# A change to a kernel

A Trainium2 kernel in Tile. Each change is traced through the code before it is run; then its result is given, and at the end why.

## The inputs

From the reference program:

~~~python
D_MODEL = 2048
BATCH = 1
SEQ = 512
DEPTH = 2
CHUNK = 64
N_A_LAYERS = DEPTH // 2
N_B_LAYERS = DEPTH - N_A_LAYERS
EPS = 1e-6
A_INNER = 2 * D_MODEL
A_HEADS = 8
A_DV = A_INNER // A_HEADS
A_QK = A_INNER // 2
A_DK = A_QK // A_HEADS
CONV_W = 4
A_COLS = 2 * A_QK + 3 * A_INNER + 2 * A_HEADS
A_V0 = 2 * A_QK
A_O0 = A_V0 + A_INNER
A_Z0 = A_O0 + A_INNER
A_G0 = A_Z0 + A_INNER
B_HEADS = 16
B_DH = D_MODEL // B_HEADS
B_WIDTH = B_HEADS * B_DH
LEFT_CHUNKS = 8
BAND = (LEFT_CHUNKS + 1) * CHUNK
MAX_REL = 128
kernel_name = "yoco_mlstm_chunk_relpos_hybrid"
F32 = jnp.float32
_drawn_inputs = setup_inputs
def setup_inputs(seed: int = 0) -> dict:
    key = jax.random.key(seed)
    ks = jax.random.split(key, 24)
    def nrm(k, shape, fan):
        return jax.random.normal(k, shape, F32) * (fan ** -0.5)
    def small(k, shape, s):
        return jax.random.normal(k, shape, F32) * s
    x = jax.random.normal(ks[0], (BATCH, SEQ, D_MODEL), F32)
    c = jax.random.normal(ks[1], (BATCH, D_MODEL), F32)
    ada_w = 0.5 * nrm(ks[2], (DEPTH, D_MODEL, 3 * D_MODEL), D_MODEL)
    ada_b = small(ks[3], (DEPTH, 3 * D_MODEL), 0.02)
    g_pre = 1.0 + small(ks[4], (DEPTH, D_MODEL), 0.05)
    g_post = 1.0 + small(ks[5], (DEPTH, D_MODEL), 0.05)
    a_w_in = nrm(ks[6], (N_A_LAYERS, D_MODEL, A_COLS), D_MODEL)
    a_conv_w = nrm(ks[7], (N_A_LAYERS, CONV_W, 2 * A_QK), CONV_W)
    a_conv_b = small(ks[8], (N_A_LAYERS, 2 * A_QK), 0.02)
    i_bias = small(ks[9], (N_A_LAYERS, A_HEADS), 0.1)
    f_bias = jnp.linspace(3.0, 6.0, A_HEADS, dtype=F32)[None, :] + small(ks[10], (N_A_LAYERS, A_HEADS), 0.1)
    a_gate_b = jnp.concatenate([i_bias, f_bias], axis=-1)
    a_g_head = 1.0 + small(ks[11], (N_A_LAYERS, A_INNER), 0.05)
    a_w_out = nrm(ks[12], (N_A_LAYERS, A_INNER, D_MODEL), A_INNER)
    kv_ada_w = 0.5 * nrm(ks[13], (D_MODEL, 2 * D_MODEL), D_MODEL)
    kv_ada_b = small(ks[14], (2 * D_MODEL,), 0.02)
    kv_g = 1.0 + small(ks[15], (D_MODEL,), 0.05)
    kv_w = nrm(ks[16], (D_MODEL, 2 * B_WIDTH), D_MODEL)
    b_w_in = nrm(ks[17], (N_B_LAYERS, D_MODEL, 2 * B_WIDTH), D_MODEL)
    b_rel = small(ks[18], (N_B_LAYERS, B_HEADS, 2 * MAX_REL + 1), 0.5)
    b_w_out = nrm(ks[19], (N_B_LAYERS, B_WIDTH, D_MODEL), B_WIDTH)
    return {"x": x, "c": c, "ada_w": ada_w, "ada_b": ada_b, "g_pre": g_pre, "g_post": g_post,
            "a_w_in": a_w_in, "a_conv_w": a_conv_w, "a_conv_b": a_conv_b, "a_gate_b": a_gate_b,
            "a_g_head": a_g_head, "a_w_out": a_w_out, "kv_ada_w": kv_ada_w, "kv_ada_b": kv_ada_b,
            "kv_g": kv_g, "kv_w": kv_w, "b_w_in": b_w_in, "b_rel": b_rel, "b_w_out": b_w_out}
def setup_inputs(seed=0):
    import zlib
    import numpy as np
    out = dict(_drawn_inputs(seed))
    spreads = {}
    factors = {'a_conv_b': 8.0, 'a_g_head': 3.719, 'kv_ada_b': 3.282, 'kv_g': 5.639}
    for name, (base, spread) in spreads.items():
        noise = np.random.default_rng([zlib.crc32(name.encode()), seed]).standard_normal(out[name].shape)
        drawn = base * np.exp(spread * noise) if base else spread * noise
        out[name] = __import__('jax').numpy.asarray(drawn.astype(out[name].dtype))
    for name, factor in factors.items():
        out[name] = (out[name] * factor).astype(out[name].dtype)
    return out
~~~

## The kernel

This version passes the check below. Parts that the changes do not touch are left out, as marked.

~~~python
from contextlib import ExitStack
import numpy as np
import concourse.bass as bass
import concourse.tile as tile
from concourse import mybir
from concourse._compat import with_exitstack
F32 = mybir.dt.float32
F32R = mybir.dt.float32r
AF = mybir.ActivationFunctionType
ALU = mybir.AluOpType
AX = mybir.AxisListType
P = 128
D = 2048
S = 512
KT = D // P
NH = 8
DK = 256
DV = 512
INNER = 4096
V0 = 4096
O0 = V0 + INNER
Z0 = O0 + INNER
G0 = Z0 + INNER
BH = 16
EPS = 1e-6
NEG = -1.0e30
REL = 257
EXTW = 640
AHEAD = 300
# ... lines 30 to 36 stand in the diff
ATT_PAIRS = 8
UNITS = KT // 2
def unit_order(f):
    return [*range(f, f + 1), 0, *range(f + 1, UNITS), *range(1, f)] if f < UNITS else [*range(UNITS)]
def first_steps():
    out = [("lead", k, 0) for k in range(*BLOCKS[0])]
    for b, (k0, k1) in enumerate(BLOCKS):
        lead = list(range(*BLOCKS[b + 1])) if b + 1 < len(BLOCKS) else []
        later = [(h, ka) for h in range(1, FIRST) for ka in range(k0, k1, 2)]
        done = 0
# ... lines 47 to 52 left out
def stream():
# ... lines 54 to 68 left out
    for b, k, h in first_steps():
        add("a_w_in", [k] if b == "lead" else [k, k + 1], V0 + h * DV)
    for h in range(FIRST, NH):
        tile_b("a_w_in", V0 + h * DV)
    for h in range(NH):
        for c in (h * DK, V0 // 2 + h * DK):
# ... lines 75 to 77 left out
    for k0 in (0, KT):
        for pair, g in out_steps(k0):
            tile_b("a_w_out", g * 512, k0, k0 + KT)
    for _ in PAIRS:
        for g in range(2):
            tile_b("kv_w", D + g * 512)
    for i in range(UNITS):
        tile_s("kv_w", 2 * i * P, (2 * i + 1) * P, KEY_PAIRS[i])
    for g in range(2, 4):
        tile_b("kv_w", D + g * 512)
    for h in range(BH):
        tile_s("b_w_in", h * P, D + h * P, ATT_PAIRS)
    for g in range(3):
        tile_b("b_w_out", g * 512)
    for _ in PAIRS:
# ... lines 93 to 99 left out
KVB = CB + 96
GPRE = KVB + 32
GPOST = GPRE + 32
# ... lines 103 to 109 left out
def hybrid_trunk(ctx, tc, xT, xN, c, adaT, cols, wst, wg, ext, kc, out):
    nc = tc.nc
    order = stream()
    const = ctx.enter_context(tc.tile_pool(name="const", bufs=1))
    dram = ctx.enter_context(tc.tile_pool(name="scr", bufs=1, space=bass.MemoryType.DRAM))
    xp = ctx.enter_context(tc.tile_pool(name="xp", bufs=KT))
    psP = ctx.enter_context(tc.tile_pool(name="psP", bufs=5, space=bass.MemoryType.PSUM))
    psA = ctx.enter_context(tc.tile_pool(name="psA", bufs=3, space=bass.MemoryType.PSUM))
    def pool(name, bufs=1, **kw):
        return tc.tile_pool(name=name, bufs=bufs, reuse_waits="tile", **kw)
    wp = ctx.enter_context(tc.tile_pool(name="wp", bufs=3))
    ysc = dram.tile([NH, P, 4, S], F32, name="ysc")
    vrow = [dram.tile([4, P, S], F32, name=f"vrow{h}") for h in range(NH)]
    scd = dram.tile([D], F32, name="scd")
    gsc = dram.tile([2, NH, S], F32, name="gsc")
    xsc = dram.tile([4, P, D], F32, name="xsc")
# ... lines 126 to 137 left out
    ssq = const.tile([P, 16], F32, name="ssq")
    rsn = const.tile([P, 4], F32, name="rsn")
    ssum = const.tile([P, S], F32, name="ssum")
# ... lines 141 to 144 left out
    ident = kcs[:, 0:128]
# ... lines 146 to 158 left out
    def rawtile(name):
        return wp.tile([P, 1024], F32, tag="raw", name=name, bufs=3)
    def load():
        i, at, _ = wpos
        mat, units = order[i]
        n = sum(w for blocks, _ in units for _, _, w in blocks)
        raw = rawtile(f"wr{i}")[:, :n]
        nc.sync.dma_start(raw, wst[at : at + P * n].rearrange("(p n) -> p n", p=P))
        group.update(raw=raw, n=n, sums=None)
        sevens = [u for u, (_, seven) in enumerate(units) if seven]
        if sevens:
            t = wsp[0].tile([P, 1024], F32, tag="ws", name=f"ws{i}", bufs=2)
            us = slice(sevens[0], sevens[-1] + 1)
            r, t4 = (v.rearrange("p (u a b) -> p u a b", u=2, a=4)[:, us] for v in (raw, t))
# ... lines 173 to 181 left out
    def stage():
        i, at, u = wpos
# ... lines 184 to 187 left out
        with tc.high_priority(ahead[0]):
# ... lines 189 to 193 left out
            split(hi[:, :m], lo[:, :m], group["raw"][:, c0 : c0 + m])
# ... lines 195 to 198 left out
    def wpiece(want):
# ... lines 200 to 202 left out
        assert mat == want
        early = t is not None or AHEAD_ALL
        if early and wpos[0] < len(order):
            stage()
        staged.pop(0)
        if t is not None:
# ... lines 209 to 211 left out
    def mm(ps, a, b, start, stop):
        nc.tensor.matmul(ps, a, b, start=start, stop=stop)
    def mm3(ps, ah, al, bh, bl, start, stop):
        mm(ps, ah, bh, start, False)
        mm(ps, ah, bl, False, False)
        mm(ps, al, bh, False, stop)
    def proj_v(mat, k, n, pss, first, last):
        hi, lo = wpiece(mat)
        for m, ps in enumerate(pss):
            t = slice(m * P, (m + 1) * P)
            for j in range(n):
                w = slice(j * 512, (j + 1) * 512)
                mm3(ps, h1[k + j][:, 0, t], h1[k + j][:, 1, t], hi[:, w], lo[:, w], k + j == first, k + j == last)
    def proj_b(mat, xs, pss, ms=range(4), kts=KT, at={}, late=0):
        held = []
        for k0 in range(0, kts, 2):
# ... lines 228 to 230 left out
            if k0 >= kts - 2 * late and k0 < kts - 2:
                continue
            for group in [[pm] for pm in zip(pss, ms)] if k0 == kts - 2 else [list(zip(pss, ms))]:
                for ka, hi, lo in held:
                    for j in range(2):
                        k = ka + j
                        x = xs(k) if callable(xs) else xs[k]
                        w = slice(j * 512, (j + 1) * 512)
                        for ps, m in group:
                            t = slice(m * P, (m + 1) * P)
                            mm3(ps, x[:, 0, t], x[:, 1, t], hi[:, w], lo[:, w], k == 0, k == kts - 1)
            held.clear()
    def proj_s(mat, xs, ss, f, z1, z2, name, at={}):
        h0, h1_ = slice(0, 256), slice(256, 512)
        D, C, A, B = [newp(f"ps_{n}{name}") for n in "dcab"]
        begun = set()
        def acc(hi, lo, ps, cols, b, x, last=False):
            start = id(ps) not in begun
            begun.add(id(ps))
            w = slice(b * P, (b + 1) * P)
            mm3(ps[:, cols], hi[:, w], lo[:, w], x[:, 0, :], x[:, 1, :], start, last)
        def plain(k, hi, lo, halves=(0, 1)):
            for t in halves:
                for j in range(2):
                    acc(hi, lo, (A, B)[t], slice(0, S), 2 * j + t, xs[2 * k + j])
        def seven(k):
            s, x0, x1 = ss[k], xs[2 * k], xs[2 * k + 1]
            d = [(D, h0, 0, x0[:, :, h0]), (D, h1_, 5, s[1])]
# ... lines 259 to 275 left out
        for i in range(first, UNITS):
# ... lines 277 to 286 left out
            for step in steps:
                acc(*w, *step, end and (step[0] is B or step[1] is h1_))
        with tc.high_priority(AHEAD):
            nc.scalar.copy(z1[:, 0, :], D[:, h0])
            nc.vector.tensor_tensor(z2[:, 1, :], z1[:, 0, :], D[:, h1_], op=ALU.subtract)
# ... lines 292 to 299 left out
    def half_sums(raw, pl, tag, name, bufs):
        a11, a12, a21, a22 = (raw[:, i // 2, i % 2, :] for i in range(4))
# ... lines 302 to 306 left out
        for h in range(2):
            s = pl.tile([P, 2, S], F32R, tag=tag, name=f"{name}_{h}", bufs=bufs)
            split(s[:, 0, :], s[:, 1, :], raw[:, h].rearrange("p a t -> p (a t)"))
            out.append(s)
        return out[1][:, :, :256], out[1][:, :, 256:], out[0][:, :, :256], out[0][:, :, 256:]
    def three_sums(raw, pl, name, bufs):
        a11, a12, a21, a22 = (raw[:, i // 2, i % 2, :] for i in range(4))
# ... lines 314 to 319 left out
        split(s[:, 0, :].rearrange("p (a t) -> p a t", a=2), s[:, 1, :].rearrange("p (a t) -> p a t", a=2), raw[:, :, 1, :])
# ... lines 321 to 323 left out
    def newa(name):
        return psA.tile([P, S], F32, tag="a", name=name)
    def modulated(x, rstd, a, shift, hi, lo, tmp):
        nc.vector.scalar_tensor_tensor(tmp, x, a, rstd, op0=ALU.mult, op1=ALU.mult)
        nc.scalar.activation(hi, tmp, AF.Identity, bias=shift)
        nc.vector.scalar_tensor_tensor(lo, tmp, shift, hi.bitcast(F32), op0=ALU.add, op1=ALU.subtract)
    phA = ExitStack()
    tp = phA.enter_context(pool("t1", bufs=4, side="right"))
    mst = ExitStack()
    ap_ = mst.enter_context(pool("ada", side="right"))
    scB = ap_.tile([P, D], F32, name="scB")
    vst = ExitStack()
    vp = vst.enter_context(pool("va"))
    st = ExitStack()
    sp = st.enter_context(pool("start"))
# ... lines 339 to 341 left out
    def ada_load(i, j, p, n, pin=lambda ins: ins):
        at = p.tile([P, D // 2], F32, tag="ada", name=f"ada{i}_{j}", bufs=n)
        pin(nc.sync.dma_start(at, adaT[i, :, j * D // 2 : (j + 1) * D // 2]))
        return i, j, at
    def ada_sum(i, j, at, pin=lambda ins: ins):
        pin(nc.vector.tensor_tensor_reduce(
            at, at, scB[:, j * D // 2 : (j + 1) * D // 2], 1.0, mod[:, i : i + 1] if j else col(CB + i),
            ALU.mult, ALU.add, mod[:, i : i + 1]
        ))
    def amul_col(slot, scale_i, g_i):
        nc.vector.scalar_tensor_tensor(
            amul[:, slot : slot + 1], mod[:, scale_i : scale_i + 1], one_c, col(g_i), op0=ALU.add, op1=ALU.mult
# ... lines 354 to 356 left out
    pin = tc.keep_in_program_order
    crow = [tp.tile([P, S], F32, tag="t", name=f"crow{i}")[0:1] for i in range(4)]
# ... lines 359 to 361 left out
    rstd0 = ssum
# ... lines 363 to 372 left out
    for i in range(4):
        ps = newp(f"ps_c{i}")
        mm(ps, ones_f[0:1, :], crow[i], True, True)
        nc.scalar.activation(scB[:, i * S : (i + 1) * S], ps, AF.Silu)
    nc.sync.dma_start(scd.unsqueeze(0), scB[0:1, :])
    pss = newa("ps_x")
    def token_sums(x, first, last):
        for m in range(4):
            mm(pss[:, m : m + 1], x[:, m * P : (m + 1) * P], ones_f[:, 0:1], first and m == 0, last and m == 3)
    for q in range(4):
        pair = []
        for i in range(2):
# ... lines 385 to 387 left out
            pair.append(sq[:, 0, :])
        if q < 3:
            pin(nc.vector.tensor_tensor(pair[0], pair[0], pair[1], op=ALU.add))
            token_sums(pair[0], q == 0, False)
        else:
            token_sums(pair[0], False, False)
            token_sums(pair[1], False, True)
    rc = sp.tile([P, 4], F32, name="rc")
    nc.scalar.activation(rc, pss[:, 0:4], AF.Sqrt, bias=eps_c, scale=1.0 / D)
# ... lines 397 to 399 left out
    psr = newa("ps_rb")
    for m in range(4):
        dg = tp.tile([P, S], F32, tag="t", name=f"dg{m}")[:, :P]
        pin(nc.vector.tensor_scalar(dg, ident, rc[:, m : m + 1], None, op0=ALU.mult))
        mm(psr[:, m * P : (m + 1) * P], ones_f, dg, m == 0, m == 3)
# ... lines 405 to 409 left out
    va = [[vp.tile([P, S], F32, name=f"va{h}_{m}") for m in range(4)] for h in range(1, FIRST)]
    def rows_input(k):
# ... lines 412 to 414 left out
        amul_col(k, KT + k, GPRE + k)
        ht = xp.tile([P, 2, S], F32R, tag="x", name=f"h1_{k}")
        tmp = tp.tile([P, S], F32, tag="t", name=f"h1t_{k}")
        modulated(xt[k], rstd0 if k else psr, amul[:, k : k + 1], mod[:, k : k + 1], ht[:, 0, :], ht[:, 1, :], tmp)
        h1.append(ht)
    def keep_rows(h, m, ps):
        v = tp.tile([P, S], F32, tag="t", name=f"vk{h}_{m}")
        nc.scalar.copy(v, ps)
        nc.sync.dma_start(vrow[h][m], v)
    for b, k, h in first_steps():
# ... lines 425 to 429 left out
        if k == k0:
            ps = [newp(f"ps_l{h}_{k}")] + [newa(f"ps_l{h}_{k}_{m}") for m in range(1, 4)]
# ... lines 432 to 447 left out
    wsp.append(ctx.enter_context(tc.tile_pool(name="wsp", bufs=2, reuse_waits="tile")))
    hq = phA.enter_context(pool("hq"))
    bp = mst.enter_context(pool("ada1", side="right"))
    gst = ExitStack()
    hp = gst.enter_context(pool("gates", side="right"))
    graw = tp.tile([P, KT, 16], F32, tag="t", name="graw")
# ... lines 454 to 456 left out
    def gates():
        g_ps = newa("ps_g")
        for k in range(KT):
            for i in range(2):
                mm(g_ps[:32], gw[:, k, :], h1[k][:, i, :], k == 0 and i == 0, k == KT - 1 and i == 1)
        g32 = tp.tile([P, S], F32, tag="t", name="g32")
        nc.scalar.copy(g32[:32], g_ps[:32])
        ps_i, ps_f = newa("ps_li"), newa("ps_f")
        mm(ps_i[:8], sel[:, 0:8], g32[:32], True, True)
        mm(ps_f[:8], sel[:, 8:16], g32[:32], True, True)
        f, u, w = (hp.tile([P, S], F32, name=f"gate_{t}")[:8] for t in "fuw")
        e = ssum[:8]
        gbi, gbf = cl[:8, GB : GB + 1], cl[:8, GB + 1 : GB + 2]
        nc.scalar.activation(f, ps_f[:8], AF.Identity, bias=gbf)
# ... lines 471 to 475 left out
        nc.vector.tensor_tensor(e, e, w, op=ALU.mult)
        nc.scalar.activation(u, u, AF.Ln)
        nc.vector.tensor_tensor(u, u, e, op=ALU.subtract)
        nc.vector.scalar_tensor_tensor(f, f, 0.0, u, op0=ALU.min, op1=ALU.subtract)
        on = tp.tile([P, S], F32, tag="t", name="gate_one")[:8]
        nc.vector.memset(on, 1.0)
        nc.vector.tensor_tensor_scan(u, on, f, 0.0, ALU.mult, ALU.add)
        nc.vector.scalar_tensor_tensor(e, ps_i[:8], gbi, u, op0=ALU.add, op1=ALU.subtract)
        nc.vector.tensor_tensor_scan(w, e, e, 0.0, ALU.max, ALU.max)
        nc.vector.tensor_scalar(on, w, -1.0, None, op0=ALU.mult)
        nc.sync.dma_start(gsc[0], on)
# ... lines 487 to 495 stand in the diff
        nc.scalar.activation(acc, ps, AF.Identity, bias=col(CBIAS + ch), scale=col(CW + 96 + ch))
        for d in range(1, 4):
            nc.vector.scalar_tensor_tensor(
                acc[:, d:], ps[:, : S - d], col(CW + 32 * (3 - d) + ch), acc[:, d:], op0=ALU.mult, op1=ALU.add
            )
        nc.scalar.activation(acc, acc, AF.Silu)
        t = hp.tile([P, 2, S], F32R, tag="qk", name=f"qk_{name}", bufs=4)
        split(t[:, 0, :], t[:, 1, :], acc)
        return t
    def sums(ps, x, name):
        t = hp.tile([P, 2, S], F32R, tag="qk", name=f"sp_{name}", bufs=4)
        split(t[:, 0, :], t[:, 1, :], x)
        mm(ps, ones_r, t[:, 0, :], True, False)
        mm(ps, ones_r, t[:, 1, :], False, True)
    half_cols = [2 * KT + i for i in range(KT)] + [96 + i for i in range(32)][:HALF_KV]
    pending = [(i, j) for i in half_cols for j in range(2)]
    loaded = []
    def background(n):
        for a in loaded:
            ada_sum(*a, tc.keep_in_program_order)
        loaded.clear()
        for b, (i, j) in enumerate(pending[:n]):
# ... lines 518 to 542 stand in the diff
    def gates_out(layer, a=0, b=KT):
        gg = ggate[:, layer * KT + a : layer * KT + b]
        c0 = 48 * layer + 2 * KT
        g0 = GPOST + layer * KT
        nc.vector.tensor_tensor(gg, mod[:, c0 + a : c0 + b], cl[:, g0 + a : g0 + b], op=ALU.mult)
        ps = newa(f"ps_gg{layer}_{a}")
        nc.tensor.transpose(ps[: b - a, :P], gg, ident)
        row = tp.tile([P, S], F32, tag="t", name=f"gg{layer}_{a}")[: b - a, :P]
        nc.scalar.copy(row, ps[: b - a, :P])
        nc.sync.dma_start(ggd[layer, a:b], row)
    h1s = []
    def head_sums():
# ... lines 555 to 561 left out
        a, b = slice(0, 256), slice(256, 512)
# ... lines 563 to 568 left out
    def head_splits():
# ... lines 570 to 574 left out
        a, b = slice(0, 256), slice(256, 512)
# ... lines 576 to 580 left out
    def pair(c, name, at={}):
        z1, z2 = (acp.tile([P, 2, 256], F32, tag="so", name=f"{name}_{i}", bufs=6) for i in range(2))
        proj_s("a_w_in", h1, h1s, HEAD_PAIRS, z1, z2, name, at)
        return [z.rearrange("p a t -> p (a t)") for z in (z1, z2)]
    def scores(h, j, qk, pr, nm, nmd, tot):
        n = S - P * j
        t0 = min(P * j, 256)
        ps = newa(f"ps_s{h}_{j}")
        for kk in range(2):
            q, k = qk[kk], qk[2 + kk]
            s = slice(j * P, (j + 1) * P)
            mm3(ps[:, : S - t0], k[:, 0, s], k[:, 1, s], q[:, 0, t0:], q[:, 1, t0:], kk == 0, kk == 1)
        psn = ps[:, P * j - t0 : S - t0]
        e = tp.tile([P, S], F32, tag="t", name=f"e{h}_{j}")
        a = aT[:, j, h : h + 1]
        nc.scalar.activation(e[:, 0:P], nmd[:, j, :], AF.Exp, bias=a)
        if n > P:
            nc.scalar.activation(e[:, P:n], nm[:, P * (j + 1) :], AF.Exp, bias=a)
        if j < 3:
            nc.vector.scalar_tensor_tensor(e[:, :n], psn, DK**-0.5, e[:, :n], op0=ALU.mult, op1=ALU.mult)
            t = hp.tile([P, 2, n], F32R, tag=f"p{j}", name=f"p{h}_{j}")
            split(t[:, 0, :], t[:, 1, :], e[:, :n])
        else:
            t = hp.tile([P, n], F32, tag=f"p{j}", name=f"p{h}_{j}")
            nc.vector.scalar_tensor_tensor(t, psn, DK**-0.5, e[:, :n], op0=ALU.mult, op1=ALU.mult)
        pr.append(t)
        if j == 0:
            tot.append(e)
        else:
            nc.vector.tensor_tensor(
                tot[0][:, P * j :], tot[0][:, P * j :], e[:, :n] if j < 3 else t, op=ALU.add
            )
    for h in range(FIRST, NH):
# ... lines 614 to 619 stand in the diff
        proj_b("a_w_in", lambda k: h1[k], pv, at=at)
# ... lines 621 to 627 stand in the diff
                background(3)
            gates_out(0)
            mst.close()
            hrst = ExitStack()
            hr = hrst.enter_context(pool("hr", bufs=4, side="right"))
    head_splits()
    head_sums()
    head_splits()
    assert len(h1s) == HEAD_PAIRS
    hrst.close()
    hst = ExitStack()
    acp = hst.enter_context(pool("acc"))
    hp = hst.enter_context(pool("head"))
    ones_r = hp.tile([P, P], F32R, name="ones_r")
# ... lines 642 to 654 stand in the diff
        nmd = hp.tile([P, 4, P], F32, tag="nmd", name=f"nmd{h}")
        nc.sync.dma_start(nm, gsc[0, h].partition_broadcast(P))
        nc.sync.dma_start(em, gsc[1, h].partition_broadcast(P))
        nc.gpsimd.tensor_tensor(
            nmd, nm.rearrange("p (a b) -> p a b", a=4), maskd.unsqueeze(1).to_broadcast([P, 4, P]), op=ALU.add
        )
        pr, tot, v = [], [], []
        def rows_back(m):
            if m == 3:
                t = hp.tile([P, S], F32, tag="v3", name=f"v{h}_{m}")
                nc.sync.dma_start(t, vrow[h][m])
            else:
                raw = tp.tile([P, S], F32, tag="t", name=f"vr{h}_{m}")
                nc.sync.dma_start(raw, vrow[h][m])
                t = hp.tile([P, 2, S], F32R, tag="qk", name=f"v{h}_{m}", bufs=4)
                split(t[:, 0, :], t[:, 1, :], raw)
            v.append(t)
        score = [lambda j=j: scores(h, j, qk, pr, nm, nmd, tot) for j in range(4)]
        fetch = [lambda m=m: rows_back(m) for m in range(4)]
# ... lines 674 to 679 stand in the diff
            nc.vector.tensor_tensor(o, o, sz, op=ALU.mult)
            so.append(o)
        tot = tot[0]
        den = newa(f"ps_d{h}")
        sums(den, tot, f"d{h}")
        dd = tp.tile([P, S], F32, tag="t", name=f"dd{h}")
        nc.scalar.activation(dd, den, AF.Abs)
        nc.vector.tensor_tensor(dd, dd, em, op=ALU.max)
        nc.scalar.activation(dd, dd, AF.Square, scale=EPS**0.5)
        sqs = hp.tile([P, S], F32, tag="nmd", name=f"sqs{h}")
        for i in range(4):
            d = slice(i * P, (i + 1) * P)
            ps = newa(f"ps_n{h}_{i}")
            for j in range(3):
                mm3(ps[:, P * j :], v[j][:, 0, d], v[j][:, 1, d], pr[j][:, 0, :], pr[j][:, 1, :], j == 0, False)
            mm(ps[:, 384:], v[3][:, d], pr[3], False, True)
            if i == 0:
                nc.scalar.activation(sqs, ps, AF.Square)
            else:
                sq = tp.tile([P, S], F32, tag="t", name=f"sq{h}_{i}")
                nc.scalar.activation(sq, ps, AF.Square)
                nc.vector.tensor_tensor(sqs, sqs, sq, op=ALU.add)
            nc.vector.scalar_tensor_tensor(so[i], ps, col(GHEAD + 4 * h + i), so[i], op0=ALU.mult, op1=ALU.mult)
        ps = newa(f"ps_q{h}")
        sums(ps, sqs, f"q{h}")
        nc.vector.scalar_tensor_tensor(dd, ps, 1.0 / DV, dd, op0=ALU.mult, op1=ALU.add)
        nc.vector.tensor_scalar(dd, dd, 1e-34, 1e35, op0=ALU.max, op1=ALU.min)
        nc.scalar.activation(dd, dd, AF.Sqrt)
        nc.vector.reciprocal(dd, dd)
        for i in range(4):
            nc.vector.tensor_tensor(so[i], so[i], dd, op=ALU.mult)
            nc.sync.dma_start(ysc[h, :, i, :], so[i])
    def amul_cols(a, m, g):
# ... lines 713 to 718 stand in the diff
    scp = tst.enter_context(pool("sch", side="right"))
    tp = tst.enter_context(pool("t2", bufs=3, side="right"))
    nst = ExitStack()
    np_ = nst.enter_context(pool("turn", bufs=6, side="right"))
    rst = [ExitStack(), ExitStack()]
    rp = [rst[i].enter_context(pool(f"rp{i}", side="right")) for i in (1, 0)][::-1]
    yst = ExitStack()
    yp = yst.enter_context(pool("yin", bufs=3))
    ys = []
    def y_tile(k):
        while len(ys) <= k:
# ... lines 730 to 743 stand in the diff
    def evac(ps, m, g, dst):
        nc.vector.tensor_tensor(dst, ps, gb, op=ALU.mult)
        nc.scalar.activation(newa(f"sqy{m}_{g}"), ps, AF.Square, accum_out=ssq[:, 4 * m + g : 4 * m + g + 1])
    def row_rstd(m):
        r = rsn[:, m : m + 1]
        nc.vector.reduce_sum(r, ssq[:, 4 * m : 4 * m + 4], axis=AX.X)
# ... lines 750 to 763 stand in the diff
        row_rstd(m)
    def key_input(k, tmp, t):
        w = t.stop - t.start
        nc.scalar.activation(tmp, tmp, AF.Identity, bias=mod[:, 96 + k : 97 + k], scale=amul[:, KT + k : KT + k + 1])
        if len(hkv) <= k:
            hkv.append(xp.tile([P, 2, S], F32R, tag="x", name=f"hkv{k}"))
        split(hkv[k][:, 0, t], hkv[k][:, 1, t], tmp)
    def turned(pair, gs, use):
        ms = PAIRS[pair]
        t = slice(2 * P * pair, 2 * P * (pair + 1))
        for g in gs:
            xn = []
            for i, m in enumerate(ms):
                n = np_.tile([P, S], F32, tag="n", name=f"xn{m}_{g}")
                nc.vector.tensor_scalar(n, yt[m][g], rsn[:, m : m + 1], None, op0=ALU.mult)
                xn.append(n)
            for kk in range(2):
                k = 4 * g + 2 * kk
                ps = newa(f"ps_x{pair}_{k}")
                for j in range(2):
                    for i in range(2):
                        c0 = (2 * j + i) * P
                        nc.tensor.transpose(
                            ps[:, c0 : c0 + P], xn[i][:, (2 * kk + j) * P : (2 * kk + j + 1) * P], ident
                        )
                keep = np_.tile([P, 2, 2 * P], F32, tag="n", name=f"xk{pair}_{k}")
                nc.scalar.copy(keep.rearrange("p a t -> p (a t)"), ps)
                nc.sync.dma_start(nsc[pair][k // 2].rearrange("p (a t) -> p a t", a=2), keep)
                if use:
                    for j in range(2):
                        key_input(k + j, ps[:, j * 2 * P : (j + 1) * 2 * P], t)
    def kept(k):
        tmp = tp.tile([P, 2, 2, 2 * P], F32, tag="f", name=f"xt{k}", bufs=2)
        for pair in range(2):
            nc.sync.dma_start(tmp[:, pair], nsc[pair][k].rearrange("p (a t) -> p a t", a=2))
        return tmp
    hkv = []
    yr = [rp[m // 2].tile([P, D], F32, name=f"y{m}") for m in range(4)]
    yt = [[yr[m][:, g * S : (g + 1) * S] for g in range(4)] for m in range(4)]
    def rows(k0, g, ms, at):
        ps = [newp(f"ps_y{k0}_{g}_{m}") for m in ms]
        proj_b("a_w_out", lambda k: y_tile(k0 + k), ps, ms=ms, at=at)
        with tc.high_priority(AHEAD):
            for p, m in zip(ps, ms):
                if k0 == 0:
                    nc.scalar.copy(yt[m][g], p)
                else:
                    y = yt[m][g]
                    nc.vector.tensor_tensor(y, y, p, op=ALU.add)
                    nc.scalar.activation(newa(f"sqy{m}_{g}"), y, AF.Square, accum_out=ssq[:, 4 * m + g : 4 * m + g + 1])
                    nc.vector.tensor_tensor(y, y, gb, op=ALU.mult)
    step = [0]
    def first_half():
        step[0] += 1
        y_half()
        if step[0] % 2:
            y_half()
    def keyed(k):
        for kk in (k // 2, k // 2 + 1):
            tmp = tp.tile([P, S], F32, tag="t", name=f"xp{kk}")
            nc.gpsimd.dma_start(tmp, nsc[0][kk])
            for i in range(2):
                key_input(2 * kk + i, tmp[:, 2 * P * i : 2 * P * (i + 1)], slice(0, 2 * P))
    for g in range(4):
        rows(0, g, range(4), {k: first_half for k in range(0, KT, 2)})
    for pair, g in out_steps(KT):
        gate_row(0, g)
# ... lines 831 to 848 stand in the diff
        for i, (p, m) in enumerate(zip(pv, ms)):
            if g < 2:
                v = tp.tile([P, S], F32, tag="t", name=f"v{g}_{m}")
            else:
                if i % 2 == 0:
                    z = zp.tile([P, 2, S], F32, tag="z", name=f"v{g}_{m}")
                v = z[:, i % 2, :]
            nc.scalar.copy(v, p)
            nc.sync.dma_start(vsc[g][m], v)
# ... lines 858 to 862 left out
    def input_sums(n=1):
        for _ in range(n):
            late = len(hs) == KT // 2
            k = len(h2s) if late else len(hs)
# ... lines 867 to 871 left out
            raw = fetched.pop(0)
            for i in range(2):
                c = 2 * k + i
                r = raw[:, :, i, :]
                shift, a = (48 + c, 2 * KT + c) if late else (96 + c, KT + c)
                nc.scalar.activation(r, r, AF.Identity, bias=mod[:, shift : shift + 1], scale=amul[:, a : a + 1])
            if late:
                h2s.append(three_sums(raw, kq, f"h2s{k}", ATT_PAIRS))
            else:
                hs.append(half_sums(raw, kp, "k", f"hs{k}", KT))
    residual(2)
# ... lines 883 to 889 stand in the diff
        if pair == 0:
            rst[1].close()
            nst.close()
            kst = ExitStack()
            kp = kst.enter_context(pool("kp", bufs=KT))
# ... lines 895 to 913 stand in the diff
        n = -(-ATT_PAIRS // 2)
        ks = [k for k in range((g - 2) * n, min((g - 1) * n, ATT_PAIRS))]
        values(g, range(4), {2 + 4 * i: input_sums for i, k in enumerate(ks)})
    h2 = []
    for k in range(0, KT, 2):
        raw = kept(k // 2)
        for i in range(2):
            c = k + i
            h2.append(xp.tile([P, 2, S], F32R, tag="x", name=f"h2_{c}"))
            r = raw[:, :, i, :]
            nc.vector.tensor_scalar(
                r, r, amul[:, 2 * KT + c : 2 * KT + c + 1], mod[:, 48 + c : 49 + c], op0=ALU.mult, op1=ALU.add
            )
        if k // 2 < ATT_PAIRS:
            nc.vector.tensor_tensor(raw[:, 1, 0, :], raw[:, 1, 0, :], raw[:, 1, 1, :], op=ALU.subtract)
            h2s[k // 2][0] = h2[k][:, :, 256:]
        for i in range(2):
            hi, lo = (h2[k + i][:, j, :].rearrange("p (a t) -> p a t", a=2) for j in range(2))
            split(hi, lo, raw[:, :, i, :])
    zst.close()
    tst.close()
    tail = ExitStack()
    at = tail.enter_context(pool("att", side="right"))
    kv = []
    def fetch(h):
        t = at.tile([P, 2, S], F32, tag="kv", name=f"kv{h}", bufs=3)
        nc.sync.dma_start(t[:, 0, :], ksc[h // 2][:, h % 2, :])
        d = slice((h % 4) * P, (h % 4 + 1) * P)
        nc.sync.dma_start(t[:, 1, :].rearrange("p (a t) -> p a t", a=4), vsc[h // 4][:, :, d].rearrange("m p t -> p m t"))
        kv.append(t)
    fetch(0)
    def queries(h, mid):
# ... lines 946 to 952 left out
        split(q[:, 0, :], q[:, 1, :], qz[:, P:S])
        sz = qz[:, S:]
        nc.scalar.activation(sz, sz, AF.Silu)
        k = at.tile([P, 2, S], F32R, tag="kk", name=f"k{h}")
        split(k[:, 0, :], k[:, 1, :], kv[h][:, 0, :])
        bias = at.tile([P, S], F32, tag="b", name=f"bias{h}")
        b0 = bsc[h]
        nc.sync.dma_start(bias, bass.AP(b0.tensor, b0.offset + P - 1, [[EXTW - 1, P], [1, S]]))
        nc.vector.memset(bias[:64, 448:512], NEG)
# ... lines 962 to 991 stand in the diff
            else:
                t = at.tile([P, n], F32, tag=f"pt{j}", name=f"pt{h}_{j}")
                nc.scalar.copy(t, ps[:, :n])
            pts.append(t)
        v = at.tile([P, 2, 384], F32R, tag="vv", name=f"vv{h}")
        split(v[:, 0, :], v[:, 1, :], kv[h][:, 1, :384])
        return pts, v
    def mixed(h, pts, v, sz):
        ps = newa(f"ps_o{h}")
        for j in range(3):
            d = slice(P * j, P * (j + 1))
            mm3(ps[:, P * j :], v[:, 0, d], v[:, 1, d], pts[j][:, 0, :], pts[j][:, 1, :], j == 0, False)
        mm(ps[:, 384:], kv[h][:, 1, 384:], pts[3], False, True)
        nc.vector.tensor_tensor(sz, ps, sz, op=ALU.mult)
        nc.sync.dma_start(y2c[h // 2][:, h % 2, :], sz)
    qs, ptv, szs = {}, {}, {}
    def attend(h, pr):
        if h > 1:
            mixed(h - 2, *ptv.pop(h - 2), szs.pop(h - 2))
        if 0 < h <= BH:
            pr.extend(weights(h - 1, *qs.pop(h - 1)))
    for h in range(BH):
        pr = []
        qs[h], szs[h] = queries(h, lambda: attend(h, pr))
        if h:
            ptv[h - 1] = flipped(h - 1, pr)
    ast.close()
    ost = ExitStack()
    op = [ost.enter_context(pool("op0", bufs=8))]
    tp = ost.enter_context(pool("t3", bufs=2))
    gp = ost.enter_context(pool("gate"))
    scB = gp.tile([P, D], F32, name="scG")
    nc.sync.dma_start(scB, scd.partition_broadcast(P))
    yo = [[] for _ in range(4)]
    x2 = []
    def last_rows():
        tail.close()
        op.append(ost.enter_context(pool("op1", bufs=8)))
        rp = ost.enter_context(pool("x2", bufs=8))
# ... lines 1031 to 1035 left out
    pr = []
    def turn_last():
        ptv[BH - 1] = flipped(BH - 1, pr)
    ending = {2: lambda: attend(BH, pr), 6: turn_last, 8: lambda: attend(BH + 1, None)}
    y2 = []
    def y2_tile(k):
        while len(y2) <= k:
            i = len(y2)
            raw = wsp[0].tile([P, 2, S], F32, tag="ws", name=f"y2r{i}", bufs=2)
            nc.sync.dma_start(raw, y2c[i // 2])
            for j in range(2):
                t = xp.tile([P, 2, S], F32R, tag="x", name=f"y2_{i + j}")
                split(t[:, 0, :], t[:, 1, :], raw[:, j, :])
                y2.append(t)
        return y2[k]
    def finish(m):
        rs = row_rstd(m)
        for g in range(4):
            y = yo[m][g]
            nc.vector.scalar_tensor_tensor(y, y, rs, x2[m][g], op0=ALU.mult, op1=ALU.add)
            nc.sync.dma_start(out[m, :, g * S : (g + 1) * S], y)
    left = {g: [(80 + 4 * g + i, j) for i in range(4) for j in range(2)] for g in range(4)}
    held = []
    def last_gates(g, n):
        for i, j, at in held:
            nc.vector.tensor_tensor_reduce(
                at, at, scB[:, j * D // 2 : (j + 1) * D // 2], 1.0, mod[:, i : i + 1] if j else col(CB + i),
                ALU.mult, ALU.add, mod[:, i : i + 1]
            )
        held.clear()
# ... lines 1066 to 1087 stand in the diff
            with tc.high_priority(AHEAD):
                for p, m in zip(ps, pair):
                    yo[m].append(op[g // 2].tile([P, S], F32, tag="o", name=f"yo{m}_{g}"))
                    evac(p, m, g, yo[m][g])
        if g == 0:
            last_rows()
    finish(2)
    finish(3)
    assert wpos[0] == len(order) and not staged
    ost.close()
def layouts(x, c, ada_w, ada_b, g_pre, g_post, a_w_in, a_conv_w, a_conv_b, a_gate_b, a_g_head,
# ... lines 1099 to 1103 left out
    xN = np.ascontiguousarray(x[0].reshape(4, P, D))
    adaT = np.concatenate([ada_w[0].T, ada_w[1].T, kv_ada_w.T], 0).reshape(128, P, D)
# ... lines 1106 to 1110 left out
    assert cols.shape == (P, NCOL)
# ... lines 1112 to 1128 left out
    return {
        "xT": xT, "xN": xN, "c": np.ascontiguousarray(c[0]), "adaT": np.ascontiguousarray(adaT), "cols": np.ascontiguousarray(cols),
        "wst": wst, "wg": wg, "ext": ext, "kc": kc,
    }
def kernel(**inputs):
# ... lines 1134 to 1140 left out
    args.append(nc.dram_tensor("out", (4, P, D), F32, kind="ExternalOutput").ap())
# ... lines 1142 to 1144 left out
    return r.results[0]["out"].reshape(1, S, D)
~~~

## The check

Each version is built for the chip and then run in the instruction-level simulator with its race detector on. The run must end, and the outputs must be finite and agree with the reference within bounds. A version can fail by a data race, a semaphore race, a deadlock, NaN or inf, wrong values, a read of memory that it has not written, or a refusal by the build. The simulator fills memory that was never written with NaN and refuses most reads of bytes that still belong to an earlier tile. Tile gives a tile its slot at its first write; tiles of one tag take their slots in the order in which the code first writes them, while other ready work may be reordered; a deadlock over slots is found when the kernel is built.

## Change 1, to the kernel above

~~~diff
--- before.py
+++ after.py
@@ -30,7 +30,8 @@
 PAIRS = [(0, 1), (2, 3)]
 BLOCKS = [(0, 2), (2, 6), (6, 10), (10, 14), (14, 16)]
 FIRST = 4
-HALF_KV = 16
+HALF_KV = 8
+QUARTERS = 16
 AHEAD_ALL = False
 KEY_PAIRS = [6, 7, 8, 8, 8, 8, 8, 8]
 HEAD_PAIRS = 6
@@ -487,9 +488,10 @@
         nc.vector.tensor_tensor(w, u, w, op=ALU.add)
         nc.scalar.activation(w, w, AF.Exp, scale=-1.0)
         nc.sync.dma_start(gsc[1], w)
+    def gates_turned():
         pt = newa("ps_at")
         for j in range(4):
-            nc.tensor.transpose(pt[:, j * 8 : j * 8 + 8], e[:, j * P : (j + 1) * P], ident[:8, :8])
+            nc.tensor.transpose(pt[:, j * 8 : j * 8 + 8], ssum[:8, j * P : (j + 1) * P], ident[:8, :8])
         nc.vector.tensor_copy(aT.rearrange("p a b -> p (a b)"), pt[:, :32])
     def conv(ps, ch, name):
         acc = tp.tile([P, S], F32, tag="t", name=f"cv_{name}")
@@ -518,25 +520,29 @@
             p, bufs = (ap_, ADA_BUFS) if b < ADA_BUFS else (bp, 1)
             loaded.append(ada_load(i, j, p, bufs, tc.keep_in_program_order))
         del pending[:n]
-    late_cols = [*range(96 + HALF_KV, 128)], [*range(48, 64)], [*range(64, 80)]
+    heads_end = 96 + HALF_KV + QUARTERS
+    late_cols = [*range(heads_end, 128)], [*range(48, 64)], [*range(64, 80)]
+    quarters = [(j, i) for j in range(4) for i in range(96 + HALF_KV, heads_end)]
     halves = [(j, i) for cs in late_cols for j in range(2) for i in cs]
     sch = [None, None]
     begun = []
-    def late_half(tile=None):
+    def late_part(parts, w, sc, tile=None):
         for j, i, t in begun:
             tc.keep_in_program_order(nc.vector.tensor_tensor_reduce(
                 t, t, sch[1], 1.0, mod[:, i : i + 1] if j else col(CB + i), ALU.mult, ALU.add, mod[:, i : i + 1]
             ))
         begun.clear()
-        if not halves or tile is None:
+        if not parts or tile is None:
             return
-        j, i = halves.pop(0)
-        if sch[0] != j:
-            sch[:] = j, scp.tile([P, D // 2], F32, tag="sc", name=f"sch{i}_{j}")
-            nc.sync.dma_start(sch[1], scd[j * D // 2 : (j + 1) * D // 2].partition_broadcast(P))
-        t = tile(f"al{j}_{i}")
-        tc.keep_in_program_order(nc.sync.dma_start(t, adaT[i, :, j * D // 2 : (j + 1) * D // 2]))
+        j, i = parts.pop(0)
+        if sch[0] != (j, w):
+            sch[:] = (j, w), sc([P, w], F32, tag="sc", name=f"sch{w}_{i}_{j}")
+            nc.sync.dma_start(sch[1], scd[j * w : (j + 1) * w].partition_broadcast(P))
+        t = tile([P, w], F32, tag="al", name=f"al{w}_{j}_{i}")
+        tc.keep_in_program_order(nc.sync.dma_start(t, adaT[i, :, j * w : (j + 1) * w]))
         begun.append((j, i, t))
+    def late_half(tile=None):
+        late_part(halves, D // 2, scp.tile, tile)
     def add_at(at, more):
         for k, f in more.items():
             at[k] = f if k not in at else lambda f=f, g=at[k]: (g(), f())
@@ -614,6 +620,8 @@
         at = {k: lambda k=k: background((3, 2)[k // 2 % 2]) for k in range(0, KT, 2)}
         if h == FIRST:
             add_at(at, {8: gates})
+        if h == FIRST + 1:
+            add_at(at, {2: gates_turned})
         if h == NH - 1:
             at = {k: lambda: (head_splits(), head_sums()) for k in range(2, KT, 2)}
         pv = [newp(f"ps_v{h}_{m}") for m in range(4)]
@@ -621,7 +629,7 @@
         with tc.high_priority(AHEAD):
             for m in range(4):
                 keep_rows(h, m, pv[m])
-        if h == FIRST:
+        if h == FIRST + 1:
             gst.close()
         if h == NH - 2:
             while loaded or pending:
@@ -642,13 +650,16 @@
     nc.vector.memset(ones_r.bitcast(F32), 1.0)
     maskd = hp.tile([P, P], F32, name="maskd")
     nc.sync.dma_start(maskd, kc[:, 144:272])
+    def quarter():
+        late_part(quarters, S, lp1.tile, lp2.tile)
+    lp1, lp2 = hst.enter_context(pool("lsc")), hst.enter_context(pool("lal", bufs=2))
     for h in range(NH):
         for i in (2 * h, 2 * h + 1):
             nc.sync.dma_start(bsc[i], ext[i].partition_broadcast(P))
         chs = [2 * h, 2 * h + 1, 16 + 2 * h, 16 + 2 * h + 1]
         qk = []
         for i in (0, 2):
-            zs = pair((i // 2) * (V0 // 2) + h * DK, f"zq{h}_{i}")
+            zs = pair((i // 2) * (V0 // 2) + h * DK, f"zq{h}_{i}", {4: quarter})
             qk += [conv(zs[j], chs[i + j], f"{h}_{i + j}") for j in range(2)]
         nm = hp.tile([P, S], F32, tag="nm", name=f"nm{h}")
         em = ssum
@@ -674,6 +685,7 @@
         hooks = [{6: score[0]}, {1: score[1], 4: score[2], 7: score[3]}, {1: fetch[0], 3: fetch[1], 5: fetch[2], 7: fetch[3]}, {}]
         so = []
         for i in range(4):
+            add_at(hooks[i], {k: quarter for k in ((4,), (3, 6), (2,), (2, 5))[i]})
             o, sz = pair(O0 + h * DV + i * P, f"zo{h}_{i}", hooks[i])
             nc.scalar.activation(o, o, AF.Sigmoid)
             nc.scalar.activation(sz, sz, AF.Silu)
@@ -713,6 +725,8 @@
         nc.vector.scalar_tensor_tensor(
             amul[:, a : a + KT], mod[:, m : m + KT], one_c, cl[:, g : g + KT], op0=ALU.add, op1=ALU.mult
         )
+    quarter()
+    assert not quarters
     hst.close()
     phA.close()
     tst = ExitStack()
@@ -730,14 +744,14 @@
             h, q = divmod(len(ys), 4)
             with tc.high_priority(AHEAD):
                 raw = yp.tile([P, 2, S], F32, tag="yr", name=f"yr{h}_{q}", bufs=2)
-                nc.sync.dma_start(raw, ysc[h, :, q : q + 2, :])
+                nc.gpsimd.dma_start(raw, ysc[h, :, q : q + 2, :])
                 for i in range(2):
                     t = xp.tile([P, 2, S], F32R, tag="x", name=f"y{h}_{q + i}")
                     split(t[:, 0, :], t[:, 1, :], raw[:, i, :])
                     ys.append(t)
         return ys[k]
     def y_half():
-        late_half(lambda name: yp.tile([P, D // 2], F32, tag="al", name=name, bufs=3))
+        late_half(lambda *a, **kw: yp.tile(*a, **kw, bufs=3))
     gb = ssum
     def gate_row(layer, g):
         nc.sync.dma_start(gb, ggd[layer, 4 * g : 4 * g + 4, :].rearrange("k p -> (k p)").partition_broadcast(P))
@@ -750,14 +764,19 @@
         nc.scalar.activation(r, r, AF.Sqrt, bias=eps_c, scale=1.0 / D)
         nc.vector.reciprocal(r, r)
         return r
+    xrs = {}
+    def residual_rows(m):
+        p, tag = (tp, "f") if m % 2 == 0 else (np_, "xr")
+        xrs[m] = [p.tile([P, 2 * S], F32, tag=tag, name=f"xr{m}_{i}", bufs=2) for i in range(2)]
+        for i in range(2):
+            nc.vector.tensor_copy(xrs[m][i][:, 0:1], ssq[:, 4 * m + 2 : 4 * m + 3])
+            nc.gpsimd.dma_start(xrs[m][i], xN[m, :, 2 * i * S : 2 * (i + 1) * S])
     def residual(m):
         rs = row_rstd(m)
         for i in range(2):
             d = slice(2 * i * S, 2 * (i + 1) * S)
-            xr = tp.tile([P, 2 * S], F32, tag="f", name=f"xr{m}_{i}", bufs=2)
-            nc.sync.dma_start(xr, xN[m, :, d])
             y = yr[m][:, d]
-            nc.vector.scalar_tensor_tensor(y, y, rs, xr, op0=ALU.mult, op1=ALU.add)
+            nc.vector.scalar_tensor_tensor(y, y, rs, xrs[m][i], op0=ALU.mult, op1=ALU.add)
             for g in (2 * i, 2 * i + 1):
                 nc.scalar.activation(newa(f"sqx{m}_{g}"), yt[m][g], AF.Square, accum_out=ssq[:, 4 * m + g : 4 * m + g + 1])
             nc.sync.dma_start(xsc[m, :, d], y)
@@ -831,18 +850,24 @@
         at = {}
         if pair is None:
             at = {k: first_half for k in range(0, KT, 2)}
+        elif pair == 0:
+            if g == 3:
+                residual_rows(0)
+                residual_rows(1)
+            at = {k: y_half for k in range(2, KT, 4)}
         elif pair == 1 and g == 2:
-            late_half()
+            y_half()
+            assert not halves, len(halves)
+            amul_cols(2 * KT, 48 + KT, GPRE + KT)
             amul_cols(KT, 96 + KT, KVG)
             at = {0: lambda: residual(0), 2: lambda: residual(1), 12: lambda: turned(0, [0], False)}
         elif pair == 1:
             at = {2 * i - 2: lambda i=i: turned(0, [i], False) for i in range(1, 4)}
             at |= {6 + 2 * i: lambda i=i: keyed(4 * i) for i in range(4)}
+            add_at(at, {k: lambda m=m: residual_rows(m) for k, m in ((2, 2), (6, 3))})
         rows(KT, g, range(4) if pair is None else PAIRS[pair], at)
     yst.close()
     rst[0].close()
-    def kv_half():
-        late_half(lambda name: alp.tile([P, D // 2], F32, tag="al", name=name))
     def values(g, ms, at={}):
         pv = [newp(f"ps_kv{g}_{m}") for m in ms]
         proj_b("kv_w", hkv, pv, ms=ms, at=at)
@@ -883,7 +908,7 @@
     residual(3)
     for pair, ms in enumerate(PAIRS):
         for g in range(2):
-            turn = {4 * i: lambda i=i: turned(1, [i], True) for i in range(4)} if pair == 0 and g == 1 else {}
+            turn = {2 + 4 * i: lambda i=i: turned(1, [i], True) for i in range(4)} if pair == 0 and g == 1 else {}
             if pair:
                 turn = {k: input_sums for k in (2, 6, 12)}
             values(g, ms, turn)
@@ -895,19 +920,14 @@
     summer[0] = nc.gpsimd
     zst = ExitStack()
     zp = zst.enter_context(pool("zp", bufs=2, side="right"))
-    alp = zst.enter_context(pool("late", bufs=1, side="right"))
     for i in range(KT // 2):
         z = zp.tile([P, 4, 256], F32, tag="z", name=f"zk{i}")
         ready = len(hs)
         at = {4: input_sums} if ready < KT // 2 else {}
-        add_at(at, {k: kv_half for k in (0, 2, 4)})
         assert ready == KEY_PAIRS[i]
         proj_s("kv_w", hkv, hs, ready, z[:, 0:2, :], z[:, 2:4, :], f"k{i}", at)
         nc.sync.dma_start(ksc[i].rearrange("p a t -> p (a t)"), z.rearrange("p a t -> p (a t)"))
     kst.close()
-    late_half()
-    assert not halves, len(halves)
-    amul_cols(2 * KT, 48 + KT, GPRE + KT)
     ast = ExitStack()
     kq = ast.enter_context(pool("kq"))
     for g in range(2, 4):
@@ -962,30 +982,36 @@
         return (qz[:, :P], q, k, bias), sz
     def weights(h, q0, q, k, bias):
         mx = at.tile([P, 12], F32, tag="mx", name=f"mx{h}", bufs=2)
-        pr = []
+        pr, pss = [], [None] * 4
+        both = newa(f"ps_s{h}_0")
+        for i in (0, 2, 1, 3):
+            n = P * (i + 1)
+            ps = both[:, :P] if i == 0 else both[:, P:] if i == 2 else newa(f"ps_s{h}_{i}")[:, :n]
+            if i == 0:
+                mm(ps, q0, kv[h][:, 0, :P], True, True)
+            else:
+                t = slice(P * (i - 1), P * i)
+                mm3(ps, q[:, 0, t], q[:, 1, t], k[:, 0, :n], k[:, 1, :n], True, True)
+            pss[i] = ps
         for i in range(4):
             n = P * (i + 1)
-            ps = newa(f"ps_s{h}_{i}")
-            if i == 0:
-                mm(ps[:, :n], q0, kv[h][:, 0, :P], True, True)
-            else:
-                t = slice(P * (i - 1), P * i)
-                mm3(ps[:, :n], q[:, 0, t], q[:, 1, t], k[:, 0, :n], k[:, 1, :n], True, True)
             s = at.tile([P, n], F32, tag=f"s{i}", name=f"s{h}_{i}")
             m, l, r = (mx[:, 3 * i + j : 3 * i + j + 1] for j in range(3))
-            nc.vector.tensor_tensor_reduce(s, ps[:, :n], bias[:, S - n :], -1.0, 3e38, ALU.add, ALU.min, m)
+            nc.vector.tensor_tensor_reduce(s, pss[i], bias[:, S - n :], -1.0, 3e38, ALU.add, ALU.min, m)
             nc.scalar.activation(s, s, AF.Exp, bias=m, scale=-1.0, accum_out=l)
             nc.vector.reciprocal(r, l)
             nc.vector.tensor_scalar(s, s, r, None, op0=ALU.mult)
             pr.append(s)
         return pr
     def flipped(h, pr):
-        pts = []
+        pts, pss = [], [newa(f"ps_t{h}_{j}") for j in range(3)]
+        pss = [pss[0], pss[1], pss[2], pss[2][:, 256:]]
+        for j in range(4):
+            for i in range(j, 4):
+                nc.tensor.transpose(pss[j][:, P * (i - j) : P * (i - j + 1)], pr[i][:, P * j : P * (j + 1)], ident)
         for j in range(4):
             n = S - P * j
-            ps = newa(f"ps_t{h}_{j}")
-            for i in range(j, 4):
-                nc.tensor.transpose(ps[:, P * (i - j) : P * (i - j + 1)], pr[i][:, P * j : P * (j + 1)], ident)
+            ps = pss[j]
             if j < 3:
                 t = at.tile([P, 2, n], F32R, tag=f"pt{j}", name=f"pt{h}_{j}")
                 split(t[:, 0, :], t[:, 1, :], ps[:, :n])
@@ -1066,22 +1092,19 @@
         for i, j in left[g][:n]:
             held.append(ada_load(i, j, gp, 2))
         del left[g][:n]
-    def gates_end(g):
-        last_gates(g, 0)
-        gates_out(1, 4 * g, 4 * g + 4)
     for g in range(4):
         for pair in [range(4)] if g < 3 else PAIRS:
             ps = [newp(f"ps_y1_{g}_{m}") for m in pair]
             hooks = {4: lambda: finish(0), 6: lambda: finish(1)} if pair == PAIRS[1] else {} if g else dict(ending)
             if g < 2:
                 add_at(hooks, {k: lambda g=g: last_gates(g, 2) for k in range(0, 8, 2)})
-                add_at(hooks, {8: lambda g=g: gates_end(g)})
+                add_at(hooks, {8: lambda g=g: last_gates(g, 0), 12: lambda g=g: gates_out(1, 4 * g, 4 * g + 4)})
             if g == 1:
                 add_at(hooks, {k: lambda: last_gates(2, 2) for k in range(10, 16, 2)})
             if g == 2:
                 last_gates(2, 2)
-                add_at(hooks, {2: lambda: gates_end(2)} | {k: lambda: last_gates(3, 2) for k in range(4, 12, 2)})
-                add_at(hooks, {12: lambda: gates_end(3)})
+                add_at(hooks, {2: lambda: last_gates(2, 0), 6: lambda: gates_out(1, 8, 12)} | {k: lambda: last_gates(3, 2) for k in range(4, 12, 2)})
+                add_at(hooks, {12: lambda: last_gates(3, 0), 14: lambda: gates_out(1, 12, 16)})
             proj_b("b_w_out", y2_tile, ps, ms=pair, at=hooks, late=3 if pair == PAIRS[1] else 0)
             if pair != PAIRS[1]:
                 gate_row(1, g)
~~~

### Trace

1. The diff in order.
 - Constants: `HALF_KV` goes from 16 to 8; `QUARTERS = 16` is new.
 - `gates_turned` takes the `ps_at` transposes out of `gates` and reads `ssum[:8]`.
 - `late_part` generalises `late_half` with width `w` and allocators `sc` and `tile`.
 - Hooks: `gates_turned` at h=5, k=2; `gst.close()` moves to h=5.
 - Head loop: pools `lsc` (1 x 2 KiB) and `lal` (2 x 2 KiB), `quarter` hooks, a closing `quarter()`.
 - `y_tile` loads through `nc.gpsimd`.
 - `residual_rows`: early loads into tag "f" of `tp` and tag "xr" of `np_`.
 - Row steps: `y_half` in the pair 0 steps; the flush and the assert move earlier.
 - `turn` keys become 2, 6, 10, 14; `kv_half` and `alp` go.
 - `weights` puts scores 0 and 2 in one bank; `flipped` puts j=2 and j=3 in one bank.
 - `gates_end` is split into a `last_gates` hook and a later `gates_out` hook.

2. Is `e` still alive when `gates_turned` runs? `e = ssum[:8]` in `gates`. The printed uses of `ssum` between h=4, k=8 and h=5, k=2 are only those of `gates`; `em = ssum` comes in the later head loop. `gst` closes at h=5, before `mst.close()` at h=6, so the right-hand stack order holds.

3. Do the quarters run out? `heads_end` = 96+8+16 = 120, so there are 4 x 16 = 64 parts. Per head there are two `{4: quarter}` hooks plus 1+2+1+2 = 8 calls; 8 heads give 64. The last `quarter()` sums what is in `begun`, before `hst.close()`. When j goes from 0 to 1, the pending sum is issued with the old `sch[1]` before `sch` is replaced, so it uses the right slice of `scd`. The new key (0, 1024) differs from (3, 512), so the halves get their own `scp` tile.

4. Do the halves run out before `assert not halves`? The columns are 120..127, 48..63 and 64..79: 40 x 2 = 80. `first_half` gives 8 hooks and 12 parts per step; four first-half steps give 48. `out_steps` is left out; the branches fit two None steps, then pair 0 with g=2,3 and pair 1 with g=2,3. Two None steps give 24 (72), and keys 2, 6, 10, 14 in two pair 0 steps give 8 (80). The flush follows at pair 1, g=2, before both `amul_cols`, and `yp` is still open.

5. Does `residual_rows` read unset bytes? `ssq[:, 4*m+2]` for m=0,1 is written by the pair 0, g=2 rows, and the call comes at g=3. For m=2,3 it is written at pair 1, g=2, and the calls are hooks 2 and 6 of g=3. `residual(0)` and `residual(1)`, hooks of the preceding step, read the older "f" and "xr" tiles, so those slots can be freed. `np_` closes only after the pair 0 values, past `residual(3)`. The 8 KiB growth cannot be summed, since the sizes of `wp` and of the constants are left out.

6. Does the shared bank in `weights` lose data? Score 0 is one matmul with start and stop; score 2 then begins in columns 128..511. The Trainium skill's PSUM page says `first_mm` clears bits, not data, in the bank; score 0 is complete, so its values stay. Both writes are issued on TensorE before any Vector read, and `both`, i=1 and i=3 take three `psA` slots of three.

7. Does `flipped` overlap columns? j=2 writes 0..255 of `pss[2]`; j=3 writes 256..383. Nothing accumulates. The ScalarE and VectorE reads that share the bank belong to one tile, and Tile serialises same-bank accesses of two engines within a tensor.

8. The end hooks, run by hand. g=0: loads at 0, 2, 4, 6 take eight halves, the flush is at 8, and `gates_out(1, 0, 4)` at 12. g=1: the same, with `gates_out(1, 4, 8)` at 12, and group 2 loads at 10, 12, 14. `add_at` chains both functions at key 12.

9. g=2: `last_gates(2, 2)` takes the last two of group 2. The next dict is `{2: lambda: last_gates(2, 0), 6: lambda: gates_out(1, 8, 12)} | {k: lambda: last_gates(3, 2) for k in range(4, 12, 2)}`. `range(4, 12, 2)` is 4, 6, 8, 10. Does key 6 keep both functions? The merge is the dict operator `|`, done before `add_at` sees anything, and its right side wins. Key 6 becomes `last_gates(3, 2)`, and `gates_out(1, 8, 12)` is dropped. In the old code the left side had only key 2, so nothing collided. The other new hooks, at 12 and 14, do not collide.

10. Is the dropped call made up for? `nc.sync.dma_start(ggd[layer, a:b], row)` is the only printed writer of `ggd`. Layer 1 gets rows 0..3, 4..7 and, at key 14, 12..15. The `gates_end(2)` call that wrote 8..11 is removed. After the g=2 `proj_b`, `gate_row(1, 2)` reads `ggd[1, 8:12, :]` into `gb`. Those DRAM bytes were written by nothing, since layer 0 uses other rows, so they hold the NaN fill. The declaration of `ggd` is left out.

11. Where does it go? `evac(p, m, 2, ...)` multiplies each projection by `gb`, so `yo[m][2]` is NaN for all four m. In `finish`, `scalar_tensor_tensor` keeps those in `y`, and `nc.sync.dma_start` stores `y` into `out[m, :, 1024:1536]`. The Square in `evac` reads `ps`, so `ssq` stays finite, and at least a quarter of the output columns is NaN.

12. Weighing. The accesses of steps 2 to 7 close on printed lines, apart from the space total. The lost hook is certain on every schedule, because it happens while the Python runs. Its cause is a DRAM read that nothing wrote, which could be reported as G. Since the memory is filled with NaN and the row travels by DMA into arithmetic, the forecast is that it will appear as NaN.

Verdict before the run: it produces NaN or inf (chance of passing: 4 in 100).

### Result

The version produced NaN or inf.

~~~text
NonfiniteError: ggd_100 has 65536 nan elements, 100%
~~~

## Trying a fix

Step 9 found this fault: `|` keeps only `last_gates(3, 2)` at key 6. The message's `ggd_100` is then the never-written `ggd[1, 8:12]`; 65536 is 128 partitions times the 512 values that `gate_row(1, 2)` broadcasts. Two `add_at` calls chain both hooks there; no other printed merge collides.

~~~diff
--- before.py
+++ after.py
@@ -1104,5 +1104,6 @@
             if g == 2:
                 last_gates(2, 2)
-                add_at(hooks, {2: lambda: last_gates(2, 0), 6: lambda: gates_out(1, 8, 12)} | {k: lambda: last_gates(3, 2) for k in range(4, 12, 2)})
+                add_at(hooks, {2: lambda: last_gates(2, 0), 6: lambda: gates_out(1, 8, 12)})
+                add_at(hooks, {k: lambda: last_gates(3, 2) for k in range(4, 12, 2)})
                 add_at(hooks, {12: lambda: last_gates(3, 0), 14: lambda: gates_out(1, 12, 16)})
             proj_b("b_w_out", y2_tile, ps, ms=pair, at=hooks, late=3 if pair == PAIRS[1] else 0)
~~~

At key 6 `gates_out(1, 8, 12)` now runs before `last_gates(3, 2)`, so rows 8 to 11 are written before `gate_row(1, 2)`. Group 2 was summed at key 2, and group 3 still gets its eight halves at 4, 6, 8 and 10. The patch adds one short use of `psA` and of tag "t" in `tp`, both freed by the row's copy and DMA. A race or wrong value that the NaN stop hid remains possible, yet the build and nearly all of the run already went through. Chance of passing: 90 in 100.

The patched version passed the check.

The run confirms that the lost hook was the whole failure in this check: with both functions at key 6 the version passes, and no race or wrong value was hidden behind the NaN stop. It does not cover a chip, on which the patched version was not run. The patch cures the fault with the order that `add_at` already gives, and it gives up no part of the change. The printed code shows no other place to mend.

## Why change 1 failed

The rule that decides is Python's and the code's own: `|` between two dictionaries replaces the left value of a shared key, where `add_at` chains the two functions. Before the change the left side held key 2 alone, with the sums and `gates_out` together in `gates_end(2)`, so the range of keys on the right could not meet it.

A chip would be harmed: no printed line writes these rows, and `evac` multiplies by `gb`, so in output columns 1024 to 1535 the projection, before the residual is added, would be scaled by whatever the DRAM held (not run).

The trace in hindsight. The forecast was right, by the real cause. Step 9 decided it with the key 6 collision, and step 10 found no other writer of those rows. Step 11's path to `out` lies past the reported point and was not reached in the failing run. Step 4 rested on the left-out `out_steps`, and step 5 left the space total open; the patched version keeps both pieces of code and met neither the assert nor a build refusal.

To carry over. When one scheduled hook is split into several at later keys, list the keys of every dictionary joined with `|` and check for duplicates, since only `add_at` keeps both functions. Then check that each row range of the scratch tensor still has a writer before its read.
